# Modulated gated linear-recurrence block followed by a convolutional gated feed-forward network

A Trainium2 kernel in Tile, and a series of changes to it. Each change is traced through the code, then its result is given.

The kernel normalises 1280 tokens in five passes of two row blocks, transposes them on TensorE through the PSUM pool `ps_b`, and scales and shifts each of eight 128-feature blocks with values from `md1`. Every block is then split, block 0 ahead of a loop over k and the others inside it, into a high part `hh[k]` and a low part `hl[k]`, and the loop accumulates the first input projection from them. Ten channel blocks follow with gates and scans, then the output projection, a second normalisation, a convolutional feed-forward network and a final norm. Each tile takes a slot of its pool's tag at its first write and gives it back after its last access. Inside `tc.manual_schedule` the listed engines keep program order, and dependences between engines are turned into semaphore waits.

## The inputs

The reference program's inputs, by name, type and shape:

~~~text
x: float32 [1, 1024, 1024]
c: float32 [1, 1024]
ctx: float32 [1, 256, 1024]
c_ctx: float32 [1024]
mod_w: float32 [1, 1024, 6144]
mod_b: float32 [1, 6144]
ffn_w_up: float32 [1, 1024, 5632]
ffn_conv_w: float32 [1, 3, 3, 5632]
ffn_conv_b: float32 [1, 5632]
ffn_w_down: float32 [1, 2816, 1024]
lru_w_in: float32 [1, 1024, 2560]
lru_conv_w: float32 [1, 4, 1280]
lru_conv_b: float32 [1, 1280]
lru_gate_w: float32 [1, 2, 2, 10, 128, 128]
lru_gate_b: float32 [1, 2, 2, 10, 128]
lru_lambda: float32 [1, 2, 1280]
lru_w_out: float32 [1, 1280, 1024]
hgrn_lb_logits: float32 [1, 2, 1024]
hgrn_w_in: float32 [0, 1024, 5120]
hgrn_norm_w: float32 [0, 128]
hgrn_w_out: float32 [0, 1024, 1024]
ssd_w_in: float32 [0, 1024, 6208]
ssd_conv_w: float32 [0, 4, 4096]
ssd_conv_b: float32 [0, 4096]
ssd_dt_bias: float32 [0, 2, 32]
ssd_a_log: float32 [0, 2, 32]
ssd_d: float32 [0, 32]
ssd_norm_w: float32 [0, 2048]
ssd_w_out: float32 [0, 2048, 1024]
final_norm_w: float32 [1024]
~~~

## The kernel

This version passes the check below.

~~~python
import itertools
from contextlib import ExitStack
import numpy as np
import concourse.bacc as bacc
import concourse.bass as bass
import concourse.tile as tile
from concourse import mybir
from concourse.masks import make_identity
from concourse._compat import with_exitstack
F32 = mybir.dt.float32
F32R = mybir.dt.float32r
AF = mybir.ActivationFunctionType
ALU = mybir.AluOpType
ENG = mybir.EngineType
PSUM = bass.MemoryType.PSUM
NOSYNC = mybir.DependencyInfo(mybir.DependencyClass.NoSync, mybir.DependencyReason.DATA)
P = 128
D = 1024
KD = D // P
CTX = 256
LAT = 1024
NTOK = CTX + LAT
LRU = 1280
NCH = LRU // P
FH = 2816
NF = FH // P
EPS = 1e-6
GW = 64
ROWS = LAT // GW
CHUNKS = ((0, 512), (512, 512), (1024, 256))
ON_PE = {(k, 0) for k in range(8)} | {(0, 1), (1, 1), (2, 1), (7, 1)}
PE_GAPS = {(3, 1): ((0, 0),), (4, 0): ((0, 1),), (4, 1): ((1, 0),)}
PE_NEXT = ((1, 1), (2, 0), (2, 1))
PE_STEPS = ((3, 0), (4, 0), (5, 0), (6, 0), (7, 0), (7, 1))
HF_DVE = {5, 6, 7}
REP = 16
XSPLIT = ((0, 512), (512, 1024), (1024, NTOK))
XLO_POOL = set()
HS_POOL = 0
MRAW = 5
GROUPS = tuple((j, j + 1) for j in range(0, NF, 2))
DOWN_LAST = {40: 3, 41: 1, 42: 2, 43: 3}
ON_ACT = {(9, 0), (9, 1)}
GL_POOL = set(range(2, 20))
C_CW = 0
C_CB = C_CW + 4 * NCH
C_GB = C_CB + NCH
C_LAM = C_GB + 4 * NCH
C_FW = C_LAM + 2 * NCH
C_FB = C_FW + 9 * 2 * NF
C_MB = C_FB + 2 * NF
C_C = C_MB + 6 * KD
NPAR = C_C + 2 * KD
@with_exitstack
def tile_kernel(ctx: ExitStack, tc: tile.TileContext, x, cx, par, mod_b, mod1, mod2, wyx, gw, w_out, w_up, w_down, fw, out):
    nc = tc.nc
    V, S, G, T = nc.vector, nc.scalar, nc.gpsimd, nc.tensor
    act = S.activation
    load = nc.sync.dma_start
    last = [None]
    def ordered(ins):
        if last[0] is not None:
            tc.add_manual_dep(ins.ins, last[0], NOSYNC, reason="table sets")
        last[0] = ins.ins.name
        return ins
    def pool(name, bufs=1, side=None, **kw):
        return tc.alloc_tile_pool(name=name, bufs=bufs, side=side, reuse_waits="tile", **kw)
    def lo_part(eng, lo, src, hi):
        eng.tensor_tensor(lo, src, hi.bitcast(F32), op=ALU.subtract)
    def mm(o, w, r, start, stop):
        T.matmul(o, w, r, start=start, stop=stop)
    const = ctx.enter_context(tc.tile_pool(name="const", bufs=1))
    ident = const.tile([P, P], F32, name="ident")
    make_identity(nc, ident)
    ones = const.tile([P, P], F32, name="ones")
    V.memset(ones, 1.0)
    ones_r = const.tile([P, P], F32R, name="ones_r")
    V.tensor_copy(ones_r, ones)
    pr = const.tile([P, NPAR], F32, name="pr")
    load(pr, par)
    silu_c = const.tile([P, KD, 2], F32, name="silu_c")
    V.tensor_scalar(pr[:, C_MB + KD:C_MB + 2 * KD], pr[:, C_MB + KD:C_MB + 2 * KD], 1.0, None, op0=ALU.add)
    md1 = const.tile([P, KD, 2, 2], F32, name="md1")
    eps = const.tile([P, 1], F32, name="eps")
    V.memset(eps, EPS)
    meps = const.tile([P, 1], F32, name="meps")
    V.memset(meps, -0.5 * EPS)
    stat = const.tile([P, 4, 26], F32, name="stat")
    def rstd_est(ss, nv, rs, src, junk):
        if src is not None:
            act(junk, src, AF.Square, accum_out=ss, scale=D ** -0.5)
        ordered(act(rs, ss, AF.Abs_reciprocal_sqrt, bias=eps))
        act(nv, ss, AF.Identity, bias=meps, scale=-0.5)
    def rstd_step(nv, rs, t):
        V.scalar_tensor_tensor(t, rs, rs, nv, op0=ALU.mult, op1=ALU.mult)
        V.scalar_tensor_tensor(rs, t, 1.5, rs, op0=ALU.add, op1=ALU.mult)
    dr = ctx.enter_context(tc.tile_pool(name="dr", bufs=1, space=bass.MemoryType.DRAM))
    gp = pool("gp", side="right")
    g1 = gp.tile([P, D], F32, name="g1")
    g2 = gp.tile([P, D], F32, name="g2")
    rp = pool("rp", side="right")
    sh2 = rp.tile([P, D], F32, name="sh2")
    sc2 = rp.tile([P, D], F32, name="sc2")
    hp = pool("h", side="right")
    hh, hl = {}, {}
    def h_tile(d, k, name):
        d[k] = hp.tile([P, NTOK], F32R, tag=f"{name}{k}", name=f"{name}{k}")
    def h_place(name):
        return hp.tile([P, NTOK], F32, tag=name, name="ld")[:, :D]
    wp = pool("w")
    ps_x = pool("ps_x", side="right", space=PSUM)
    ps_b = pool("ps_b", bufs=5, space=PSUM)
    def bank():
        return ps_b.tile([P, 512], F32, tag="pb", name="pb")
    def split(raw, lo_eng):
        wh = wp.tile([P, KD, P], F32R, tag="wh", name="wh", bufs=3)
        wl = wp.tile([P, KD, P], F32R, tag="wl", name="wl", bufs=3)
        S.copy(wh, raw)
        lo_part(lo_eng, wl, raw, wh)
        return wh, wl
    def load_weight(n):
        raw = wp.tile([P, KD, P], F32, tag="raw", name="raw", bufs=2)
        load(raw, wyx[n].rearrange("p (k m) -> p k m", k=KD))
        return raw
    def weight(n, lo_eng):
        return split(load_weight(n), lo_eng)
    def k_high(outs, spans, w, k):
        for i, ws in enumerate(w):
            for o, (a, n) in zip(outs, spans):
                mm(o, ws[:, k], hh[k][:, a:a + n], k == 0 and i == 0, False)
    def k_low(outs, spans, w, k):
        for o, (a, n) in zip(outs, spans):
            mm(o, w[0][:, k], hl[k][:, a:a + n], False, k == KD - 1)
    def k_step(outs, spans, w, k):
        wh, wl = w
        for o, (a, n) in zip(outs, spans):
            mm(o, wh[:, k], hh[k][:, a:a + n], k == 0, False)
            mm(o, wh[:, k], hl[k][:, a:a + n], False, False)
        for o, (a, n) in zip(outs, spans):
            mm(o, wl[:, k], hh[k][:, a:a + n], False, k == KD - 1)
    YS = ((CTX, 512), (CTX + 512, 512))
    def x_outs():
        xp = ps_x.tile([P, 1536], F32, tag="xp", name="xp")
        return xp, [xp[:, a:a + n] for a, n in CHUNKS]
    p0 = pool("p0")
    xT = p0.tile([P, KD, NTOK], F32, name="xT")
    def head_load(place, src):
        t = p0.tile([P, D], F32, tag="ld", name="ld", bufs=8) if place is None else h_place(place)
        load(t, src)
        return t
    def x_load(i):
        return head_load({8: "hh7", 9: "hh6"}.get(i), cx[i * P:(i + 1) * P] if i < 2 else x[(i - 2) * P:(i - 1) * P])
    def mod_load(k, s):
        mr[k, s] = head_load(None if s else f"hl{k}", mod1[k, :, s * D:(s + 1) * D])
    def mod_b1(k, s):
        return pr[:, C_MB + s * KD + k:C_MB + s * KD + k + 1]
    def mod_pe(k, s):
        i = 2 * k + s
        pm = pm_all[:, 2 * REP * i:2 * REP * (i + 1)]
        for kk in range(KD):
            mm(pm.rearrange("p (r v) -> p r v", v=2), mr[k, s][:, kk * P:(kk + 1) * P], silu_c[:, kk].unsqueeze(1).to_broadcast([P, REP, 2]), kk == 0, kk == KD - 1)
        pms[k, s] = pm
    def mod_dve(k, s):
        for v, row in enumerate((sh2, sc2)):
            V.scalar_tensor_tensor(junk, mr[k, s], 1.0, row, op0=ALU.mult, op1=ALU.mult, accum_out=md1[:, k, s, v:v + 1])
        V.tensor_scalar(md1[:, k, s], md1[:, k, s], mod_b1(k, s), None, op0=ALU.add)
    def modulate(k):
        for s in range(2):
            if (k, s) in ON_PE:
                act(md1[:, k, s], pms.pop((k, s))[:, :2], AF.Identity, bias=mod_b1(k, s))
        hf = xT[:, k]
        for v, t in ((1, slice(0, CTX)), (0, slice(CTX, NTOK))):
            shift, scale = (md1[:, k, s, v:v + 1] for s in range(2))
            if k in HF_DVE:
                V.tensor_scalar(hf[:, t], hf[:, t], scale, shift, op0=ALU.mult, op1=ALU.add)
            else:
                act(hf[:, t], hf[:, t], AF.Identity, bias=shift, scale=scale)
        if k:
            h_tile(hh, k, "hh")
        last[0] = S.copy(hh[k], hf).ins.name
    def low(k):
        h_tile(hl, k, "hl")
        lo_part(V, hl[k], xT[:, k], hh[k])
    def evac(p):
        for j, pts in zip((2 * p, 2 * p + 1), tps.pop(p)):
            for q, pt in enumerate(pts):
                o, pv = xT[:, 4 * q:4 * q + 4, j * P:(j + 1) * P], pt.rearrange("p (a b) -> p a b", a=4)
                (V.tensor_copy if j % 2 or q else S.copy)(o, pv)
                yield
    mr, pms, tps = {}, {}, {}
    with tc.manual_schedule(engines={ENG.PE, ENG.DVE, ENG.Activation}):
        act(silu_c, pr[:, C_C:].rearrange("p (t k) -> p k t", t=2), AF.Silu)
        act(stat[:, 0, :1], eps, AF.Abs_reciprocal_sqrt)
        xts = [x_load(j) for j in range(NTOK // P)]
        w_x = load_weight(NCH)
        mod_load(0, 0)
        h_tile(hh, 0, "hh")
        bp, _ = x_outs()
        bcs = [bp[:, :512], bp[:, 512:1024], bp[:, 1024:], bank()]
        for i, pb in enumerate(bcs):
            v, q = divmod(i, 2)
            for k in range(4):
                dg = xT[:, i, k * P:(k + 1) * P]
                V.tensor_scalar(dg, ident, silu_c[:, 4 * q + k, v:v + 1], None, op0=ALU.mult)
                mm(pb[:, k * P:(k + 1) * P], ones, dg, True, True)
        pm_all = bank()
        for p in range(5):
            ev = evac(p - 1) if p else iter(())
            ss, nv, rs, tm = (stat[:, j, 2 * p:2 * p + 2] for j in range(4))
            for j in range(2):
                act(hh[0][:, :D], xts[2 * p + j], AF.Square, accum_out=ss[:, j:j + 1], scale=D ** -0.5)
            ordered(act(rs, ss, AF.Abs_reciprocal_sqrt, bias=eps))
            next(ev, None)
            V.tensor_scalar(nv, ss, -0.5, -0.5 * EPS, op0=ALU.mult, op1=ALU.add)
            V.tensor_tensor(tm, rs, rs, op=ALU.mult)
            V.tensor_tensor(tm, tm, nv, op=ALU.mult)
            V.scalar_tensor_tensor(rs, tm, 1.5, rs, op0=ALU.add, op1=ALU.mult)
            tps[p] = []
            for a in range(2):
                j = 2 * p + a
                for block in PE_GAPS.get((p, a), ()):
                    mod_pe(*block)
                xt = xts[j]
                if a:
                    G.tensor_tensor(xt, xt, rs[:, a:a + 1].to_broadcast([P, D]), op=ALU.mult)
                else:
                    V.tensor_scalar(xt, xt, rs[:, a:a + 1], None, op0=ALU.mult)
                pts = [bank(), bank()]
                for k in range(KD):
                    T.transpose(pts[k // 4][:, k % 4 * P:(k % 4 + 1) * P], xt[:, k * P:(k + 1) * P], ident)
                tps[p].append(pts)
                if j < KD:
                    mod_load(j, 1)
                if j + 1 < KD:
                    mod_load(j + 1, 0)
                next(ev, None)
            for _ in ev:
                pass
            if p == 1:
                for i, pb in enumerate(bcs):
                    (S.copy if i < 2 else V.tensor_copy)((sh2, sc2)[i // 2][:, i % 2 * 512:i % 2 * 512 + 512], pb)
        w_y = load_weight(0)
        junk = h_place("hh7")
        w_x = split(w_x, V)
        for _ in evac(4):
            pass
        for block in PE_NEXT:
            mod_pe(*block)
        blocks = iter(PE_STEPS)
        sums = iter([(k, s) for k in range(KD) for s in range(2) if (k, s) not in ON_PE])
        def mod_next():
            block = next(sums, None)
            if block:
                mod_dve(*block)
        mod_next()
        modulate(0)
        low(0)
        xp, xo0 = x_outs()
        y0 = [bank(), bank()]
        ks = iter(range(KD))
        def y_step(n):
            for k in itertools.islice(ks, n):
                k_step(y0[:1], YS[:1], w_y, k)
        for k in range(KD):
            if k + 1 < KD:
                modulate(k + 1)
            mod_next()
            if k == 4:
                w_y = split(w_y, V)
            if k + 1 < KD:
                low(k + 1)
            k_high(xo0, CHUNKS, w_x, k)
            block = next(blocks, None)
            if block:
                mod_pe(*block)
            else:
                y_step(2)
            k_low(xo0, CHUNKS, w_x, k)
        y_step(KD)
        for k in range(KD):
            k_step(y0[1:], YS[1:], w_y, k)
    p0.release()
    gwp = pool("gwp")
    wk = pool("wk")
    mp = pool("mp")
    def mod_steps():
        for n, c in mods:
            acc = mp.tile([P, 512], F32, tag="macc", name="macc")
            G.memset(acc, 0.0)
            cols = n * D + c
            load(acc[0:1], mod_b[:, cols + 2 * D:cols + 2 * D + 512])
            yield
            for kk in range(KD):
                r = mp.tile([P, 512], F32, tag="mraw", name="mraw", bufs=MRAW)
                load(r, mod2[kk * P:(kk + 1) * P, cols:cols + 512])
                V.scalar_tensor_tensor(acc, r, silu_c[:, kk, 0:1], acc, op0=ALU.mult, op1=ALU.add)
                if kk == KD - 1:
                    full.append((n, c, acc))
                yield
    def mod_hi():
        if not full:
            return None
        n, c, acc = full.pop(0)
        ah = mp.tile([P, 512], F32R, tag="mraw", name="mah", bufs=MRAW)
        al = mp.tile([P, 512], F32R, tag="mraw", name="mal", bufs=MRAW)
        S.copy(ah, acc)
        return n, c, acc, ah, al
    def mod_lo(m):
        if m:
            n, c, acc, ah, al = m
            lo_part(V, al, acc, ah)
    def mod_sum(m):
        if not m:
            return None
        n, c, acc, ah, al = m
        pb = bank()
        mm(pb, ones_r, ah, True, False)
        mm(pb, ones_r, al, False, True)
        return n, c, pb
    def mod_done(m):
        if not m:
            return
        n, c, pb = m
        dst = (g1, sh2, sc2, g2)[n]
        V.tensor_scalar(dst[:, c:c + 512], pb, float(n == 2), None, op0=ALU.add)
    full = []
    mods = [(n, c) for n in range(4) for c in (0, 512)]
    rgd = dr.tile([NCH - 2, P, LAT], F32, name="rgd")
    rgd2 = [dr.tile([P, LAT], F32, name=f"rgd{t}") for t in (NCH - 2, NCH - 1)]
    def gate_weight(t):
        raw = wp.tile([P, 4, P], F32, tag="raw", name="raw", bufs=2)
        load(raw, gw[t].rearrange("p (k m) -> p k m", k=4))
        wh = gwp.tile([P, 4, P], F32R, tag="gh", name="gwh")
        wl = gwp.tile([P, 4, P], F32R, tag="gl", name="gwl")
        S.copy(wh, raw)
        lo_part(G, wl, raw, wh)
        return wh, wl
    def y_done(yb):
        gy = wk.tile([P, LAT], F32, tag="gy", name="gy", bufs=2)
        for q in range(2):
            ordered(act(gy[:, q * 512:(q + 1) * 512], yb[q], AF.Gelu_apprx_tanh))
        return gy
    def y_half(yb, q, w):
        for k in range(KD):
            k_step(yb[q:q + 1], YS[q:q + 1], w, k)
    def conv_centre(t, xp):
        xc = wk.tile([P, NTOK], F32, tag="xc", name="xc")
        act(xc, xp[:, :NTOK], AF.Identity, bias=pr[:, C_CB + t:C_CB + t + 1], scale=pr[:, C_CW + t * 4 + 2:C_CW + t * 4 + 3])
        return xc
    def conv_taps(t, xp, xc):
        for tap in (0, 1, 3):
            s = tap - 2
            for a, b in ((0, CTX), (CTX, NTOK)):
                oa, ob = max(a, a - s), min(b, b - s)
                V.scalar_tensor_tensor(xc[:, oa:ob], xp[:, oa + s:ob + s], pr[:, C_CW + t * 4 + tap:C_CW + t * 4 + tap + 1], xc[:, oa:ob], op0=ALU.mult, op1=ALU.add)
    def conv_split(xc):
        xh = wk.tile([P, NTOK], F32R, tag="xh", name="xh")
        xl = wk.tile([P, NTOK], F32R, tag="xl", name="xl")
        for i, (a, b) in enumerate(XSPLIT):
            S.copy(xh[:, a:b], xc[:, a:b])
            lo_part(G if i in XLO_POOL else V, xl[:, a:b], xc[:, a:b], xh[:, a:b])
        return xc, xh, xl
    def gate_mm(xs, w, d, g):
        _, xh, xl = xs
        wh, wl = w
        j = 2 * d + g
        bs = [bank() for _ in CHUNKS]
        for b, (a, n) in zip(bs, CHUNKS):
            mm(b[:, :n], wh[:, j], xh[:, a:a + n], True, False)
            mm(b[:, :n], wh[:, j], xl[:, a:a + n], False, False)
            mm(b[:, :n], wl[:, j], xh[:, a:a + n], False, True)
        return bs
    def gate_sig(t, d, g, bs):
        j = 2 * d + g
        gb = pr[:, C_GB + j * NCH + t:C_GB + j * NCH + t + 1]
        dst = wk.tile([P, NTOK], F32, tag="rb"[g], name="rb"[g], bufs=(3, 2)[g])
        for b, (a, n) in zip(bs, CHUNKS):
            o = dst[:, a:a + n] if g == 0 else b[:, :n]
            ordered(act(o, b[:, :n], AF.Sigmoid, bias=gb))
        return dst
    def gate_mul(dst, bs, xc):
        for b, (a, n) in zip(bs, CHUNKS):
            V.tensor_tensor(dst[:, a:a + n], b[:, :n], xc[:, a:a + n], op=ALU.mult)
    def decay_a(t, d, r, a):
        c = d * NCH + t
        ordered(act(a, r, AF.Exp, scale=sp[:, 4, c:c + 1]))
    def decay_b(t, d, r):
        c = d * NCH + t
        ordered(act(r, r, AF.Tanh, scale=sp[:, 5, c:c + 1]))
    def decay(t, d, r):
        a = wk.tile([P, NTOK], F32, tag="a", name="a", bufs=2)
        decay_a(t, d, r, a)
        decay_b(t, d, r)
        return a
    def recur(d, a, r, b):
        recur_in(a, r, b)
        recur_scan(d, a, b)
    def recur_in(a, r, b):
        V.scalar_tensor_tensor(r, a, 1.0, r, op0=ALU.add, op1=ALU.mult)
        V.tensor_tensor(b, b, r, op=ALU.mult)
    def recur_scan(d, a, b):
        if d == 0:
            V.tensor_tensor_scan(a, a, b, 0.0, op0=ALU.mult, op1=ALU.add)
        else:
            V.tensor_tensor_scan(a[:, CTX - 1::-1], a[:, CTX - 1::-1], b[:, CTX - 1::-1], 0.0, op0=ALU.mult, op1=ALU.add)
            V.tensor_tensor_scan(a[:, NTOK - 1:CTX - 1:-1], a[:, NTOK - 1:CTX - 1:-1], b[:, NTOK - 1:CTX - 1:-1], a[:, 0:1], op0=ALU.mult, op1=ALU.add)
    def both(a_t, r):
        hs = r[:, :LAT]
        V.tensor_tensor(hs, a_t[0][:, CTX:], a_t[1][:, CTX:], op=ALU.add)
        return hs
    def gated(t, hs, gy):
        (G if t < HS_POOL else V).tensor_tensor(hs, hs, gy, op=ALU.mult)
        load(rgd[t] if t < NCH - 2 else rgd2[t - NCH + 2], hs)
    wpairs, wraw = {}, {}
    op = None
    def wo_load(c, m):
        wraw[c, m] = wp.tile([P, 2, 512], F32, tag="raw", name="wor", bufs=2)
        load(wraw[c, m], w_out[2 * m * P:(2 * m + 2) * P, c * 512:(c + 1) * 512].rearrange("(k p) n -> p k n", p=P))
    def wo_split(pl, c, m, lo):
        raw = wraw.pop((c, m))
        wh = pl.tile([P, 2, 512], F32R, tag="wh", name="woh", bufs={id(wp): 3, id(op): 2}[id(pl)])
        wl = pl.tile([P, 2, 512], F32R, tag="wl", name="wol", bufs={id(wp): 3, id(op): 2}[id(pl)])
        S.copy(wh, raw)
        lo_part(lo, wl, raw, wh)
        wpairs[c, m] = wh, wl
    def wo_pair(pl, c, m, lo=G):
        wo_load(c, m)
        wo_split(pl, c, m, lo)
    def rg_load(pl, i, bufs):
        m = NCH if pl is op else NCH - 2
        gh, gl = (pl.tile([P, m, P], F32R, tag=n, name=n, bufs=bufs)[:, :NCH - 2] for n in ("rgh", "rgl"))
        raw = (opa if i == 0 else op if i % 2 else op0).tile([P, NCH - 2, P], F32, tag="rgr", name="rgr")
        load(raw, rgd[:, :, i * P:(i + 1) * P].rearrange("t p n -> p t n"))
        return gh, gl, raw
    def rg_all(i):
        gh = op.tile([P, NCH, P], F32R, tag="rgh", name="rgh", bufs=2)
        gl = op.tile([P, NCH, P], F32R, tag="rgl", name="rgl", bufs=2)
        raw = op.tile([P, NCH - 2, P], F32, tag="rgr", name="rgr")
        r2 = op.tile([P, 2, P], F32, tag="rg2", name="rg2", bufs=2)
        cols = slice(i * P, (i + 1) * P)
        load(raw, rgd[:, :, cols].rearrange("t p n -> p t n"))
        for j in range(2):
            load(r2[:, j], rgd2[j][:, cols])
        rgs[i] = gh, gl, raw, r2
    def rg_split(i):
        gh, gl, raw, r2 = rgs[i]
        S.copy(gh[:, :NCH - 2], raw)
        S.copy(gh[:, NCH - 2:], r2)
        lo_part(V, gl[:, :NCH - 2], raw, gh[:, :NCH - 2])
        lo_part(V, gl[:, NCH - 2:], r2, gh[:, NCH - 2:])
    def out_mm(pb, c, i, ks):
        for k in ks:
            wh, wl = wpairs[c, k // 2]
            if c == 0 and k >= NCH - 2:
                gh, gl = (r[:, i * P:(i + 1) * P] for r in last2[k])
            else:
                gh, gl = (r[:, k] for r in rgs[i][:2])
            mm(pb, gh, wh[:, k % 2], k == 0, False)
            mm(pb, gl, wh[:, k % 2], False, False)
            mm(pb, gh, wl[:, k % 2], False, k == NCH - 1)
    NL = 2 * NCH
    lam = pr[:, C_LAM:C_LAM + NL]
    sp = const.tile([P, 6, NL], F32, name="sp")
    def exp_lambda():
        ordered(act(sp[:, 0], lam, AF.Abs))
        ordered(act(sp[:, 0], sp[:, 0], AF.Exp, scale=-1.0))
    def softplus_lambda():
        V.tensor_scalar(sp[:, 1], sp[:, 0], 2.0, None, op0=ALU.add)
        V.reciprocal(sp[:, 1], sp[:, 1])
        V.tensor_tensor(sp[:, 1], sp[:, 1], sp[:, 0], op=ALU.mult)
        V.tensor_tensor(sp[:, 2], sp[:, 1], sp[:, 1], op=ALU.mult)
        V.memset(sp[:, 3], 1.0 / 19.0)
        for n in (17, 15, 13, 11, 9, 7, 5, 3, 1):
            V.tensor_tensor(sp[:, 3], sp[:, 3], sp[:, 2], op=ALU.mult)
            V.tensor_scalar(sp[:, 3], sp[:, 3], 1.0 / n, None, op0=ALU.add)
        V.scalar_tensor_tensor(sp[:, 3], sp[:, 3], 2.0, sp[:, 1], op0=ALU.mult, op1=ALU.mult)
        V.tensor_scalar(sp[:, 0], lam, -1.0, 0.0, op0=ALU.mult, op1=ALU.max)
        V.tensor_tensor(sp[:, 3], sp[:, 3], sp[:, 0], op=ALU.add)
        V.tensor_scalar(sp[:, 4], sp[:, 3], -8.0, None, op0=ALU.mult)
        V.tensor_scalar(sp[:, 5], sp[:, 3], 4.0, None, op0=ALU.mult)
    with tc.manual_schedule(engines={ENG.PE, ENG.DVE, ENG.Activation, ENG.Pool}):
        exp_lambda()
        xc = conv_centre(0, xp)
        wg = gate_weight(0)
        wx = weight(NCH + 1, G)
        conv_taps(0, xp, xc)
        gy = wk.tile([P, LAT], F32, tag="gy", name="gy", bufs=2)
        ordered(act(gy[:, :512], y0[0], AF.Gelu_apprx_tanh))
        xs = conv_split(xc)
        softplus_lambda()
        ordered(act(gy[:, 512:], y0[1], AF.Gelu_apprx_tanh))
        wy = weight(1, G)
        prev = None
        steps = mod_steps()
        def gate(d, g):
            bs = gate_mm(xs, wg, d, g)
            (r_t, b_t)[g][d] = dst = gate_sig(t, d, g, bs)
            return dst, bs
        def mod(n):
            for _ in range(n):
                next(steps, None)
        for t in range(NCH - 1):
            r_t, b_t = {}, {}
            xp, xo = x_outs()
            ks = iter(range(KD))
            def x_steps(n):
                for _ in range(n):
                    k_step(xo, CHUNKS, wx, next(ks))
            gate(0, 0)
            x_steps(1)
            if prev:
                recur_in(prev[1][0], prev[2][0], prev[3][0])
                recur_scan(0, prev[1][0], prev[3][0])
                mod(1)
            i0 = gate(0, 1)
            mh = mod_hi()
            if prev:
                recur_in(prev[1][1], prev[2][1], prev[3][1])
            gate_mul(*i0, xs[0])
            x_steps(2)
            gate(1, 0)
            if prev:
                recur_scan(1, prev[1][1], prev[3][1])
            mod_lo(mh)
            if prev:
                hs = both(prev[1], prev[2][1])
                gated(prev[0], hs, prev[4])
            x_steps(1)
            i1 = gate(1, 1)
            pm = mod_sum(mh)
            mod(3)
            wg = gate_weight(t + 1)
            wx_next = weight(NCH + t + 2, G) if t < NCH - 2 else wo_pair(wp, 0, 0)
            gate_mul(*i1, xs[0])
            mod_done(pm)
            if t == NCH - 2:
                assert not full and next(steps, 0) == 0
                mp.release()
                opa = pool("opa")
                rg0 = rg_load(opa, 0, 1)
            x_steps(4)
            a_t = {d: wk.tile([P, NTOK], F32, tag="a", name="a", bufs=2) for d in range(2)}
            decay_a(t, 0, r_t[0], a_t[0])
            decay_b(t, 0, r_t[0])
            decay_a(t, 1, r_t[1], a_t[1])
            mod(4)
            xc = conv_centre(t + 1, xp)
            decay_b(t, 1, r_t[1])
            if t == NCH - 2:
                S.copy(rg0[0], rg0[2])
                lo_part(G, rg0[1], rg0[2], rg0[0])
            wy_next = weight(t + 2, G) if t < NCH - 2 else wo_pair(wp, 0, 1)
            conv_taps(t + 1, xp, xc)
            yb = [bank(), bank()]
            for q in range(2):
                y_half(yb, q, wy)
            wx, wy = wx_next, wy_next
            ordered(act(r_t[0], r_t[0], AF.Sqrt))
            mod(1)
            xs = conv_split(xc)
            ordered(act(r_t[1], r_t[1], AF.Sqrt))
            prev = t, a_t, r_t, b_t, gy
            gy = y_done(yb)
        t = NCH - 1
        r_t, b_t = {}, {}
        gate(0, 0)
        recur(0, prev[1][0], prev[2][0], prev[3][0])
        i0 = gate(0, 1)
        gate_mul(*i0, xs[0])
        gate(1, 0)
        recur_in(prev[1][1], prev[2][1], prev[3][1])
        i1 = gate(1, 1)
        hp.release()
        ps_x.release()
        ps_f = pool("ps_f", bufs=3, side="right", space=PSUM)
        op = pool("op", side="right")
        op0 = pool("op0", side="right")
        wo_load(0, 2)
        wo_load(0, 3)
        rgs = {0: rg0, 1: rg_load(op0, 1, 3), 2: rg_load(op0, 2, 3)}
        wo_split(wp, 0, 2, V)
        wo_split(op, 0, 3, V)
        wo_load(0, 4)
        S.copy(rgs[1][0], rgs[1][2])
        S.copy(rgs[2][0], rgs[2][2])
        lo_part(V, rgs[1][1], rgs[1][2], rgs[1][0])
        rgs[3] = rg_load(op0, 3, 3)
        recur_scan(1, prev[1][1], prev[3][1])
        lo_part(V, rgs[2][1], rgs[2][2], rgs[2][0])
        rgs[4] = rg_load(op, 4, 2)
        wo_load(1, 0)
        a_t = [wk.tile([P, NTOK], F32, tag=tag, name="a") for tag in ("xh", "xl")]
        for d in range(2):
            decay_a(t, d, r_t[d], a_t[d])
            decay_b(t, d, r_t[d])
        hs8 = both(prev[1], prev[2][1])
        gated(prev[0], hs8, prev[4])
        pbs = {}
        def first(i):
            pbs[i] = ps_f.tile([P, 512], F32, tag="pb", name="pb") if i in (2, 3, 4) else bank()
            out_mm(pbs[i], 0, i, range(NCH - 2))
        first(0)
        first(1)
        for d in range(2):
            ordered(act(r_t[d], r_t[d], AF.Sqrt))
        gate_mul(*i1, xs[0])
        first(2)
        V.tensor_copy(rgs[3][0], rgs[3][2])
        lo_part(V, rgs[3][1], rgs[3][2], rgs[3][0])
        rgs[5] = rg_load(op, 5, 2)
        last2 = {NCH - 2: [op0.tile([P, LAT], F32R, name=f"r8{n}") for n in "hl"]}
        recur_in(a_t[0], r_t[0], b_t[0])
        recur_scan(0, a_t[0], b_t[0])
        first(3)
        S.copy(rgs[4][0], rgs[4][2])
        S.copy(last2[NCH - 2][0], hs8)
        lo_part(V, rgs[4][1], rgs[4][2], rgs[4][0])
        rgs[6] = rg_load(op0, 6, 3)
        first(4)
        S.copy(rgs[5][0], rgs[5][2])
        lo_part(V, rgs[5][1], rgs[5][2], rgs[5][0])
        rgs[7] = rg_load(op0, 7, 3)
        recur_in(a_t[1], r_t[1], b_t[1])
        lo_part(V, last2[NCH - 2][1], hs8, last2[NCH - 2][0])
        wo_split(op, 0, 4, V)
        wo_load(1, 1)
        first(5)
        recur_scan(1, a_t[1], b_t[1])
        for i in range(6):
            out_mm(pbs[i], 0, i, (NCH - 2,))
        for i in (6, 7):
            S.copy(rgs[i][0], rgs[i][2])
        hs = both(a_t, r_t[1])
        gated(t, hs, gy)
        last2[NCH - 1] = [op0.tile([P, LAT], F32R, tag=n, name=f"r9{n}", bufs=3) for n in ("rgh", "rgl")]
        for q in range(2):
            cols = slice(q * 512, (q + 1) * 512)
            S.copy(last2[NCH - 1][0][:, cols], hs[:, cols])
            lo_part(V, last2[NCH - 1][1][:, cols], hs[:, cols], last2[NCH - 1][0][:, cols])
        for i in range(6):
            out_mm(pbs[i], 0, i, (NCH - 1,))
        for i in (6, 7):
            lo_part(V, rgs[i][1], rgs[i][2], rgs[i][0])
        opa.release()
        wk.release()
        gwp.release()
        x1p = pool("x1")
        x1 = [x1p.tile([P, D], F32, name=f"x1_{i}") for i in range(KD)]
        def x1_load(i):
            load(x1[i], x[i * P:(i + 1) * P])
        def to_gated(i):
            V.tensor_tensor(pbs[i], pbs[i], g1[:, cs], op=ALU.mult)
        def to_x1(i):
            V.tensor_tensor(x1[i][:, cs], pbs[i], x1[i][:, cs], op=ALU.add)
        cs = slice(0, 512)
        for i in range(4):
            x1_load(i)
        rg_all(0)
        for i in range(4, KD):
            x1_load(i)
        for i in range(3):
            to_gated(i)
        to_x1(0)
        to_gated(3)
        to_x1(1)
        for i in (6, 7):
            pbs[i] = bank()
        for m in range(5):
            for i in (6, 7):
                out_mm(pbs[i], 0, i, (2 * m, 2 * m + 1))
            wo_split(wp if m < 3 else op, 1, m, V)
            if m < 3:
                wo_load(1, m + 2)
            if m == 0:
                to_gated(4)
                to_x1(2)
                to_gated(5)
                to_x1(3)
            elif m == 1:
                rg_split(0)
                rg_all(1)
                to_x1(4)
                to_x1(5)
            elif m == 3:
                rg_split(1)
        for i in (6, 7):
            to_gated(i)
            to_x1(i)
        op0.release()
        op1 = pool("op1", side="right")
        tiles = [n for j in range(NF) for n in (j, NF + j)]
        wu = {}
        us = {}
        def up_load(n):
            raw = wp.tile([P, KD, P], F32, tag="raw", name="raw", bufs=2)
            load(raw, w_up[n].rearrange("p (k m) -> p k m", k=KD))
            return raw
        def weight_up(n):
            return split(up_load(n), G)
        def up_psum(pos):
            return (ps_u2 if pos % 3 == 2 else ps_u).tile([P, LAT], F32, tag="u", name="u")
        def up_k(pos, u, q, k):
            wh, wl = wu[tiles[pos]]
            o, s = u[:, q * 512:(q + 1) * 512], slice(q * 512, (q + 1) * 512)
            mm(o, wh[:, k], h2h[:, k, s], k == 0, False)
            mm(o, wh[:, k], h2l[:, k, s], False, False)
            mm(o, wl[:, k], h2h[:, k, s], False, k == KD - 1)
        raw = up_load(tiles[0])
        wu[tiles[0]] = [op1.tile([P, KD, P], F32R, tag=n, name=n) for n in ("wh", "wl")]
        S.copy(wu[tiles[0]][0], raw)
        lo_part(V, wu[tiles[0]][1], raw, wu[tiles[0]][0])
        raw = up_load(tiles[1])
        ps_f.release()
        ps_b.release()
        ps_d = pool("ps_d", bufs=2, space=PSUM)
        ps_u = pool("ps_u", bufs=2, space=PSUM)
        ps_t = pool("ps_t", bufs=2, side="right", space=PSUM)
        h2p = pool("h2")
        h2h = h2p.tile([P, KD, LAT], F32R, name="h2h")
        h2l = h2p.tile([P, KD, LAT], F32R, name="h2l")
        xns, pts = {}, {}
        def turn(i):
            pts[i] = [ps_t.tile([P, 512], F32, tag="pt", name="pt") for q in range(2)]
            for k in range(KD):
                T.transpose(pts[i][k // 4][:, k % 4 * P:(k % 4 + 1) * P], xns[i][:, k * P:(k + 1) * P], ident)
        def h2_part(i, hi):
            for q, pt in enumerate(pts[i]):
                pv = pt.rearrange("p (k n) -> p k n", k=4)
                oh, ol = (t[:, 4 * q:4 * q + 4, i * P:(i + 1) * P] for t in (h2h, h2l))
                if hi:
                    S.copy(oh, pv)
                else:
                    lo_part(V, ol, pv, oh)
        cs = slice(512, D)
        for i in range(KD):
            if i + 2 < KD:
                rg_all(i + 2)
            pbs[i] = ps_d.tile([P, 512], F32, tag="pd", name="pd")
            out_mm(pbs[i], 1, i, range(2))
            if i > 1:
                turn(i - 2)
                h2_part(i - 2, True)
            out_mm(pbs[i], 1, i, range(2, NCH))
            if i > 1:
                h2_part(i - 2, False)
            to_gated(i)
            to_x1(i)
            if i + 2 < KD:
                rg_split(i + 2)
            if i == KD - 1:
                wu[tiles[1]] = split(raw, V)
            xns[i] = op1.tile([P, D], F32, tag="xn", name="xn", bufs=2)
            ss, nv, rs, tm = (stat[:, j, 10 + i:11 + i] for j in range(4))
            rstd_est(ss, nv, rs, x1[i], xns[i])
            rstd_step(nv, rs, tm)
            V.scalar_tensor_tensor(xns[i], x1[i], rs, sc2, op0=ALU.mult, op1=ALU.mult)
            V.tensor_tensor(xns[i], xns[i], sh2, op=ALU.add)
        for p in range(2):
            us[p] = up_psum(p)
        for k in range(3):
            up_k(0, us[0], 0, k)
        turn(KD - 2)
        h2_part(KD - 2, True)
        h2_part(KD - 2, False)
        for k in range(3, KD):
            up_k(0, us[0], 0, k)
        for k in range(KD // 2):
            up_k(1, us[1], 0, k)
        turn(KD - 1)
        h2_part(KD - 1, True)
        h2_part(KD - 1, False)
        for k in range(KD // 2, KD):
            up_k(1, us[1], 0, k)
        for p in range(2):
            for k in range(KD):
                up_k(p, us[p], 1, k)
    op1.release()
    op.release()
    rp.release()
    ps_t.release()
    ps_u2 = pool("ps_u2", side="right", space=PSUM)
    fp = pool("fp", side="right")
    TAPS = [(dy, dx) for dy in (-1, 0, 1) for dx in (-1, 0, 1) if (dy, dx) != (0, 0)]
    def conv2d(pos):
        n = tiles[pos]
        u = us.pop(pos)
        acc = fp.tile([P, LAT], F32, tag="acc", name="acc", bufs=3)
        def w(dy, dx):
            c = C_FW + (3 * (dy + 1) + dx + 1) * 2 * NF + n
            return pr[:, c:c + 1]
        act(acc, u, AF.Identity, bias=pr[:, C_FB + n:C_FB + n + 1], scale=w(0, 0))
        uv = u.rearrange("p (a b) -> p a b", b=GW)
        av = acc.rearrange("p (a b) -> p a b", b=GW)
        for dy, dx in TAPS:
            r0, r1 = max(0, -dy), ROWS - max(0, dy)
            c0, c1 = max(0, -dx), GW - max(0, dx)
            o = av[:, r0:r1, c0:c1]
            V.scalar_tensor_tensor(o, uv[:, r0 + dy:r1 + dy, c0 + dx:c1 + dx], w(dy, dx), o, op0=ALU.mult, op1=ALU.add)
        return acc
    gs, ws = {}, {}
    def down_weight(j, c):
        pl, n, tags = (fp, 512, ("dr", "dh", "dl")) if c is not None else (wp, D, ("raw", "wh", "wl"))
        cs = slice(c * 512, (c + 1) * 512) if c is not None else slice(0, D)
        raw, wh, wl = (pl.tile([P, n], dt, tag=tag, name=tag, bufs=nb)
                       for tag, dt, nb in zip(tags, (F32, F32R, F32R), (2, 4, 4) if c is not None else (2, 3, 3)))
        load(raw, w_down[j * P:(j + 1) * P, cs])
        G.tensor_tensor(raw, raw, g2[:, cs], op=ALU.mult)
        S.copy(wh, raw)
        lo_part(G, wl, raw, wh)
        for q in range(2) if c is None else (c,):
            o = q * 512 if c is None else 0
            ws[j, q] = wh[:, o:o + 512], wl[:, o:o + 512]
    def down(group, i, c, idle_act=False, bank=ps_d):
        pd = bank.tile([P, 512], F32, tag="pd", name="pd")
        ts = slice(i * P, (i + 1) * P)
        for m, j in enumerate(group):
            (wh, wl), (gh, gl) = ws[j, c], gs[j]
            mm(pd, gh[:, ts], wh, m == 0, False)
            mm(pd, gl[:, ts], wh, False, False)
            mm(pd, gh[:, ts], wl, False, m == len(group) - 1)
        xs = x1[i][:, c * 512:(c + 1) * 512]
        if idle_act:
            t = fp.tile([P, 512], F32, tag="dr", name="dt", bufs=2)
            S.copy(t, pd)
            G.tensor_tensor(xs, t, xs, op=ALU.add)
        else:
            V.tensor_tensor(xs, pd, xs, op=ALU.add)
    def prepare(g, c):
        return lambda: [down_weight(j, c) for j in GROUPS[g]]
    NG = len(GROUPS)
    todo = [(0, prepare(0, 0)), (0, prepare(0, 1))]
    for g in range(NG - 1):
        for c in range(2):
            todo += [(1, lambda g=g, i=i, c=c: down(GROUPS[g], i, c, (g, c) in ON_ACT)) for i in range(KD)]
            if g + 1 < NG - 1:
                todo.append((0, prepare(g + 1, c)))
    todo.reverse()
    def down_step(n):
        while n and todo:
            is_product, f = todo.pop()
            f()
            n -= is_product
    for pos in range(len(tiles)):
        n_down = 0 if pos < 5 else DOWN_LAST.get(pos, 4)
        if pos == 4:
            down_step(0)
        if pos > 1:
            us[pos] = up_psum(pos)
            for q in range(2):
                for k in range(KD):
                    up_k(pos, us[pos], q, k)
                    if k % 4 == 3 and n_down:
                        down_step(1)
                        n_down -= 1
        wu.pop(tiles[pos])
        if pos + 2 < len(tiles):
            wu[tiles[pos + 2]] = weight_up(tiles[pos + 2])
        else:
            down_weight(GROUPS[-1][pos + 2 - len(tiles)], None)
        acc = conv2d(pos)
        if pos % 2 == 0:
            aa = acc
        else:
            ordered(act(aa, aa, AF.Silu))
            V.tensor_tensor(aa, aa, acc, op=ALU.mult)
            gh = fp.tile([P, LAT], F32R, tag="gh", name="gh", bufs=4)
            gl = fp.tile([P, LAT], F32R, tag="gl", name="gl", bufs=4)
            S.copy(gh, aa)
            lo_part(G if pos // 2 in GL_POOL else V, gl, aa, gh)
            gs[pos // 2] = gh, gl
    down_step(len(todo))
    fwb = g1
    load(fwb, fw.to_broadcast([P, D]))
    for pl in (ps_u2, ps_u, ps_d):
        pl.release()
    ps_d = pool("ps_e", bufs=8, space=PSUM)
    ordered(act(stat[:, 2, 25:26], eps, AF.Abs_reciprocal_sqrt))
    def rows_sum(i):
        o = fp.tile([P, D], F32, tag="acc", name="o", bufs=3)
        ss, nv, rs = (stat[:, j, 18 + i:19 + i] for j in range(3))
        for c in range(2):
            cs = slice(c * 512, (c + 1) * 512)
            down(GROUPS[-1], i, c, bank=ps_d)
            if i == KD - 1:
                act(o[:, cs], x1[i][:, cs], AF.Square, accum_out=(rs, ss)[c], scale=D ** -0.5)
        if i:
            rows_out(i - 1, os.pop(i - 1))
        if i == KD - 1:
            V.tensor_tensor(ss, ss, rs, op=ALU.add)
            V.tensor_tensor(o[:, :512], x1[i][:, :512], fwb[:, :512], op=ALU.mult)
        rstd_est(ss, nv, rs, x1[i] if i < KD - 1 else None, o)
        os[i] = o
    def rows_out(i, o):
        nv, rs, t = (stat[:, j, 18 + i:19 + i] for j in range(1, 4))
        rstd_step(nv, rs, t)
        rows = out[i * P:(i + 1) * P]
        if i < KD - 1:
            V.scalar_tensor_tensor(o, x1[i], rs, fwb, op0=ALU.mult, op1=ALU.mult)
            load(rows, o)
        else:
            S.mul(o[:, :512], o[:, :512], rs)
            S.dma_start(rows[:, :512], o[:, :512])
            V.scalar_tensor_tensor(o[:, 512:], x1[i][:, 512:], rs, fwb[:, 512:], op0=ALU.mult, op1=ALU.mult)
            load(rows[:, 512:], o[:, 512:])
    with tc.manual_schedule(engines={ENG.PE, ENG.DVE, ENG.Activation}):
        os = {}
        for i in range(KD):
            rows_sum(i)
        rows_out(KD - 1, os.pop(KD - 1))
    ps_d.release()
    for pl in (fp, gp, h2p, x1p, wp):
        pl.release()
def kernel(*, x, c, ctx, c_ctx, mod_w, mod_b, ffn_w_up, ffn_conv_w, ffn_conv_b, ffn_w_down, lru_w_in, lru_conv_w,
           lru_conv_b, lru_gate_w, lru_gate_b, lru_lambda, lru_w_out, final_norm_w, **unused):
    def cols(a):
        return np.asarray(a).reshape(-1, P).T
    def tiles(w):
        n = w.shape[1] // P
        return np.ascontiguousarray(w.reshape(KD, P, n, P).transpose(2, 1, 0, 3).reshape(n, P, KD * P))
    from concourse.bass_utils import run_bass_kernel_spmd
    arr = np.asarray
    mod_w = arr(mod_w)[0]
    par = np.concatenate([
        cols(arr(lru_conv_w)[0].reshape(4, NCH, P).transpose(1, 0, 2)),
        cols(lru_conv_b), cols(lru_gate_b), cols(lru_lambda), cols(ffn_conv_w), cols(ffn_conv_b), cols(mod_b),
        cols(c), cols(c_ctx)], axis=1)
    assert par.shape == (P, NPAR)
    mod1 = np.empty((KD, P, 2, D), np.float32)
    for k in range(KD):
        for s in range(2):
            w = mod_w[:, s * D + k * P:s * D + (k + 1) * P]
            mod1[k, :, s] = w.reshape(KD, P, P).transpose(1, 0, 2).reshape(P, D) if (k, s) in ON_PE else w.T
    gate = arr(lru_gate_w)[0].reshape(4, NCH, P, P).transpose(1, 2, 0, 3).reshape(NCH, P, 4 * P)
    ins = {
        "x": arr(x)[0], "cx": arr(ctx)[0], "par": par, "mod_b": arr(mod_b),
        "mod1": mod1.reshape(KD, P, 2 * D), "mod2": mod_w[:, 2 * D:],
        "wyx": tiles(arr(lru_w_in)[0]), "gw": gate, "w_out": arr(lru_w_out)[0], "w_up": tiles(arr(ffn_w_up)[0]),
        "w_down": arr(ffn_w_down)[0], "fw": arr(final_norm_w).reshape(1, D),
    }
    ins = {k: np.ascontiguousarray(v) for k, v in ins.items()}
    nc = bacc.Bacc("TRN2", target_bir_lowering=False, num_devices=1)
    aps = {k: nc.dram_tensor(f"{k}_dram", v.shape, mybir.dt.from_np(v.dtype), kind="ExternalInput").ap() for k, v in ins.items()}
    out = nc.dram_tensor("out_0_dram", (LAT, D), F32, kind="ExternalOutput").ap()
    with tile.TileContext(nc) as tc:
        tile_kernel(tc, *[aps[k] for k in ins], out)
    nc.finalize()
    r = run_bass_kernel_spmd(nc, [{f"{k}_dram": v for k, v in ins.items()}], core_ids=[0])
    return r.results[0]["out_0_dram"].reshape(1, LAT, D)
~~~

## The check

Each version is built for the chip and then run in the instruction-level simulator with its race detector on. The run must end, and the outputs must be finite and agree with the reference within bounds. A version can fail by a data race (a PSUM bank conflict among them), a semaphore race, a deadlock, NaN or inf, wrong values, a read of memory that it has not written, or a refusal by the build. The simulator fills memory that was never written with NaN and refuses most reads of bytes that still belong to an earlier tile. Tile gives a tile its slot at its first write; tiles of one tag take their slots in the order in which the code first writes them, while other ready work may be reordered; a deadlock over slots is found when the kernel is built.

## Change 1, to the kernel above

~~~diff
--- before.py
+++ after.py
@@ -28,12 +28,12 @@
 GW = 64
 ROWS = LAT // GW
 CHUNKS = ((0, 512), (512, 512), (1024, 256))
-ON_PE = {(k, 0) for k in range(8)} | {(0, 1), (1, 1), (2, 1), (7, 1)}
+ON_PE = {(k, 0) for k in range(8)} | {(0, 1), (1, 1), (2, 1)}
 PE_GAPS = {(3, 1): ((0, 0),), (4, 0): ((0, 1),), (4, 1): ((1, 0),)}
-PE_NEXT = ((1, 1), (2, 0), (2, 1))
-PE_STEPS = ((3, 0), (4, 0), (5, 0), (6, 0), (7, 0), (7, 1))
+PE_NEXT = ((1, 1), (2, 0))
+PE_STEPS = ((2, 1), (3, 0), (4, 0), (5, 0), (6, 0), (7, 0))
 HF_DVE = {5, 6, 7}
-REP = 16
+REP = 32
 XSPLIT = ((0, 512), (512, 1024), (1024, NTOK))
 XLO_POOL = set()
 HS_POOL = 0
@@ -155,19 +155,20 @@
     def mod_b1(k, s):
         return pr[:, C_MB + s * KD + k:C_MB + s * KD + k + 1]
     def mod_pe(k, s):
-        i = 2 * k + s
-        pm = pm_all[:, 2 * REP * i:2 * REP * (i + 1)]
+        if k not in pms:
+            pms[k] = bank().rearrange("p (s r v) -> p s r v", s=8, v=2)
         for kk in range(KD):
-            mm(pm.rearrange("p (r v) -> p r v", v=2), mr[k, s][:, kk * P:(kk + 1) * P], silu_c[:, kk].unsqueeze(1).to_broadcast([P, REP, 2]), kk == 0, kk == KD - 1)
-        pms[k, s] = pm
+            mm(pms[k][:, s], mr[k, s][:, kk * P:(kk + 1) * P], silu_c[:, kk].unsqueeze(1).to_broadcast([P, REP, 2]), kk == 0, kk == KD - 1)
+    def mod_take(k):
+        pm = pms.pop(k)
+        for s in range(2):
+            if (k, s) in ON_PE:
+                act(md1[:, k, s], pm[:, s, 0], AF.Identity, bias=mod_b1(k, s))
     def mod_dve(k, s):
         for v, row in enumerate((sh2, sc2)):
             V.scalar_tensor_tensor(junk, mr[k, s], 1.0, row, op0=ALU.mult, op1=ALU.mult, accum_out=md1[:, k, s, v:v + 1])
         V.tensor_scalar(md1[:, k, s], md1[:, k, s], mod_b1(k, s), None, op0=ALU.add)
     def modulate(k):
-        for s in range(2):
-            if (k, s) in ON_PE:
-                act(md1[:, k, s], pms.pop((k, s))[:, :2], AF.Identity, bias=mod_b1(k, s))
         hf = xT[:, k]
         for v, t in ((1, slice(0, CTX)), (0, slice(CTX, NTOK))):
             shift, scale = (md1[:, k, s, v:v + 1] for s in range(2))
@@ -203,7 +204,6 @@
                 dg = xT[:, i, k * P:(k + 1) * P]
                 V.tensor_scalar(dg, ident, silu_c[:, 4 * q + k, v:v + 1], None, op0=ALU.mult)
                 mm(pb[:, k * P:(k + 1) * P], ones, dg, True, True)
-        pm_all = bank()
         for p in range(5):
             ev = evac(p - 1) if p else iter(())
             ss, nv, rs, tm = (stat[:, j, 2 * p:2 * p + 2] for j in range(4))
@@ -220,6 +220,8 @@
                 j = 2 * p + a
                 for block in PE_GAPS.get((p, a), ()):
                     mod_pe(*block)
+                    if block == (0, 1):
+                        mod_take(0)
                 xt = xts[j]
                 if a:
                     G.tensor_tensor(xt, xt, rs[:, a:a + 1].to_broadcast([P, D]), op=ALU.mult)
@@ -237,15 +239,19 @@
             for _ in ev:
                 pass
             if p == 1:
-                for i, pb in enumerate(bcs):
-                    (S.copy if i < 2 else V.tensor_copy)((sh2, sc2)[i // 2][:, i % 2 * 512:i % 2 * 512 + 512], pb)
+                for i in (3, 2):
+                    V.tensor_copy((sh2, sc2)[i // 2][:, i % 2 * 512:i % 2 * 512 + 512], bcs[i])
         w_y = load_weight(0)
         junk = h_place("hh7")
+        for i in (0, 1):
+            S.copy(sh2[:, i * 512:i * 512 + 512], bcs[i])
         w_x = split(w_x, V)
         for _ in evac(4):
             pass
         for block in PE_NEXT:
             mod_pe(*block)
+            if block == (1, 1):
+                mod_take(1)
         blocks = iter(PE_STEPS)
         sums = iter([(k, s) for k in range(KD) for s in range(2) if (k, s) not in ON_PE])
         def mod_next():
@@ -254,7 +260,6 @@
                 mod_dve(*block)
         mod_next()
         modulate(0)
-        low(0)
         xp, xo0 = x_outs()
         y0 = [bank(), bank()]
         ks = iter(range(KD))
@@ -264,15 +269,15 @@
         for k in range(KD):
             if k + 1 < KD:
                 modulate(k + 1)
+            low(k)
+            if k == 3:
+                w_y = split(w_y, V)
             mod_next()
-            if k == 4:
-                w_y = split(w_y, V)
-            if k + 1 < KD:
-                low(k + 1)
             k_high(xo0, CHUNKS, w_x, k)
             block = next(blocks, None)
             if block:
                 mod_pe(*block)
+                mod_take(block[0])
             else:
                 y_step(2)
             k_low(xo0, CHUNKS, w_x, k)
@@ -712,7 +717,7 @@
         raw = up_load(tiles[1])
         ps_f.release()
         ps_b.release()
-        ps_d = pool("ps_d", bufs=2, space=PSUM)
+        ps_d = pool("ps_d", bufs=2, side="right", space=PSUM)
         ps_u = pool("ps_u", bufs=2, space=PSUM)
         ps_t = pool("ps_t", bufs=2, side="right", space=PSUM)
         h2p = pool("h2")
~~~

The change gives each k its own ps_b bank for the modulation sums, read out by mod_take, moves block (7, 1) to VectorE, shifts the sh2 copies, low(k) and the w_y split, and puts ps_d on the right. Two things are to be checked: whether the five ps_b banks turn over without a circular wait, and whether md1[:, k] is complete before modulate(k) reads it.

`bank()` draws on five slots. At the end of pass 3 they hold two `pts` of j=6, `pms[0]` and two of j=7. In pass 4 `mod_take(0)` follows block (0, 1) and the evacuation of j=6 empties two more, which covers j=8 and `pms[1]`. The two banks of j=9 come from the VectorE evacuation of j=7, which reads only pass 3's transposes. `evac(4)` and `mod_take(1)` then empty all five; later `pms[k]` follow one at a time, and `y0` is first written at k = 6. No freeing read waits on the tile that wants its slot. On the right, `ps_d` still gives 2 + 2 + 4 = 8 banks.

`PE_STEPS` runs `mod_take(2)` to `mod_take(7)` at k = 0 to 5, while `modulate(2)` to `modulate(7)` run at k = 1 to 6. `sums` yields (3, 1) before the loop and (4, 1) to (7, 1) at k = 0 to 3, each before its `modulate`. The start flag for s = 1 clears written-bits, not data, as the Trainium skill's page "PSUM — Partial Sum Buffer" states, so the s = 0 columns survive.

Verdict: it passes the check.

Result: the version passed the check.

## Change 2, on top of change 1

~~~diff
--- before.py
+++ after.py
@@ -28,10 +28,10 @@
 GW = 64
 ROWS = LAT // GW
 CHUNKS = ((0, 512), (512, 512), (1024, 256))
-ON_PE = {(k, 0) for k in range(8)} | {(0, 1), (1, 1), (2, 1)}
+ON_PE = {(k, 0) for k in range(8)} | {(0, 1), (1, 1), (2, 1), (7, 1)}
 PE_GAPS = {(3, 1): ((0, 0),), (4, 0): ((0, 1),), (4, 1): ((1, 0),)}
 PE_NEXT = ((1, 1), (2, 0))
-PE_STEPS = ((2, 1), (3, 0), (4, 0), (5, 0), (6, 0), (7, 0))
+PE_STEPS = ((2, 1), (3, 0), (4, 0), (5, 0), (6, 0), (7, 0), (7, 1))
 HF_DVE = {5, 6, 7}
 REP = 32
 XSPLIT = ((0, 512), (512, 1024), (1024, NTOK))
~~~

The change returns block (7, 1) to ON_PE and appends it to PE_STEPS as a seventh entry after (7, 0). Two things are to be checked: whether every slice of pms[7] that mod_take(7) reads has been written by mod_pe in that same bank, and whether md1[:, 7] holds its final values before modulate(7) reads it.

With `REP = 32`, slice s of `pms[7]` covers 64 columns: 0 to 63 for s = 0 and 64 to 127 for s = 1. `PE_STEPS` hands out (7, 0) at k = 5. `mod_pe(7, 0)` takes a fresh bank and writes only columns 0 to 63, and `mod_take(block[0])` follows at once. Both (7, 0) and (7, 1) are now in `ON_PE`, so `act(md1[:, k, s], pm[:, s, 0], ...)` also reads columns 64 and 65. Every `ps_b` slot was filled across 512 columns by `bcs[3]` or a transpose bank, so those bytes still belong to an earlier `pb` tile, and the read is refused.

`md1[:, 7, 1]` has no other writer, since `sums` now leaves (7, 1) out. `modulate(7)` opens k = 6, ahead of block (7, 1) in that iteration. That block would open a second bank, because `pms.pop(7)` removed the first, and its `mod_take(7)` would read the unwritten s = 0 slice. This second fault lies one iteration later. A chip would scale block 7 with stale numbers.

Verdict: it reads memory that it has not written, or goes out of bounds.

Result: the version read memory that it had not written, or went out of bounds.

~~~text
RuntimeError: Attempt to read data for psum tensor pb_580 (id: 33) accessed memory that's potentially conflicting with
  - pb_412 (line 114, id: 25)
~~~

## Change 3, on top of change 1

~~~diff
--- before.py
+++ after.py
@@ -112,9 +112,10 @@
     ps_b = pool("ps_b", bufs=5, space=PSUM)
     def bank():
         return ps_b.tile([P, 512], F32, tag="pb", name="pb")
+    def split_places():
+        return [wp.tile([P, KD, P], F32R, tag=n, name=n, bufs=3) for n in ("wh", "wl")]
     def split(raw, lo_eng):
-        wh = wp.tile([P, KD, P], F32R, tag="wh", name="wh", bufs=3)
-        wl = wp.tile([P, KD, P], F32R, tag="wl", name="wl", bufs=3)
+        wh, wl = split_places()
         S.copy(wh, raw)
         lo_part(lo_eng, wl, raw, wh)
         return wh, wl
@@ -210,6 +211,11 @@
             for j in range(2):
                 act(hh[0][:, :D], xts[2 * p + j], AF.Square, accum_out=ss[:, j:j + 1], scale=D ** -0.5)
             ordered(act(rs, ss, AF.Abs_reciprocal_sqrt, bias=eps))
+            if p == 4:
+                w_x = w_x, *split_places()
+                S.copy(w_x[1], w_x[0])
+                for i in (0, 1):
+                    S.copy(sh2[:, i * 512:i * 512 + 512], bcs[i])
             next(ev, None)
             V.tensor_scalar(nv, ss, -0.5, -0.5 * EPS, op0=ALU.mult, op1=ALU.add)
             V.tensor_tensor(tm, rs, rs, op=ALU.mult)
@@ -243,15 +249,12 @@
                     V.tensor_copy((sh2, sc2)[i // 2][:, i % 2 * 512:i % 2 * 512 + 512], bcs[i])
         w_y = load_weight(0)
         junk = h_place("hh7")
-        for i in (0, 1):
-            S.copy(sh2[:, i * 512:i * 512 + 512], bcs[i])
-        w_x = split(w_x, V)
+        lo_part(V, w_x[2], w_x[0], w_x[1])
+        w_x = w_x[1:]
         for _ in evac(4):
             pass
         for block in PE_NEXT:
             mod_pe(*block)
-            if block == (1, 1):
-                mod_take(1)
         blocks = iter(PE_STEPS)
         sums = iter([(k, s) for k in range(KD) for s in range(2) if (k, s) not in ON_PE])
         def mod_next():
@@ -260,6 +263,7 @@
                 mod_dve(*block)
         mod_next()
         modulate(0)
+        mod_take(1)
         xp, xo0 = x_outs()
         y0 = [bank(), bank()]
         ks = iter(range(KD))
~~~

The change factors split_places out of split, moves the high-part copy of w_x and the two sh2 copies to the start of pass p == 4, and moves mod_take(1) to after modulate(0). Two things are to be checked: whether the ps_b banks still turn over while pms[1] is held until the later mod_take(1), and whether w_x[1] and w_x[2] are both written before k_high reads them.

After pass 4 the five `ps_b` slots hold the two banks of j=8, `pms[1]` and the two of j=9. Block (1, 1) writes into the bank `pms[1]` already has; only (2, 0) needs a new slot, for `pms[2]`. `evac(4)` empties four: one copy on ScalarE and three on VectorE, all placed before `modulate(0)` and reading only finished transposes. `pms[2]` therefore starts while `pms[1]` is held, two slots of five. ScalarE reaches `mod_take(1)` after `modulate(0)`, and it needs only blocks (1, 0) and (1, 1), which TensorE runs ahead of (2, 0). `modulate(1)` comes later, at k = 0.

`S.copy(w_x[1], w_x[0])` in pass 4 writes the high tile, and `lo_part(V, w_x[2], w_x[0], w_x[1])` after the passes writes the low one. `w_x = w_x[1:]` leaves that pair, and `k_high` first reads it at k = 0. The raw tile stays beside that of `w_y`, two of two `raw` slots. The `sh2` copies read `bp` before `xp` is first written.

Verdict: it passes the check.

Result: the version passed the check.

## Change 4, to the kernel above

~~~diff
--- before.py
+++ after.py
@@ -264,11 +264,10 @@
         for k in range(KD):
             if k + 1 < KD:
                 modulate(k + 1)
+            low(k)
+            if k == 3:
+                w_y = split(w_y, V)
             mod_next()
-            if k == 4:
-                w_y = split(w_y, V)
-            if k + 1 < KD:
-                low(k + 1)
             k_high(xo0, CHUNKS, w_x, k)
             block = next(blocks, None)
             if block:
~~~

The change calls low(k) in the loop in place of low(k + 1), leaves the low(0) call ahead of the loop, and moves the w_y split to k == 3, before mod_next. Two things are to be checked: whether the hl0 slot is free at each first write that low(0) makes, and whether mr[k, 0] has been fully read before low(k) writes to its place hl{k}.

`hp` has one slot for tag `hl0`, and three tiles take it in turn: `mr[0, 0]`, the tile of `low(0)` ahead of the loop, and the tile of `low(k)` at k = 0. `mr[0, 0]` is last read by `mod_pe(0, 0)` in pass 3. The second tile has a single access, its VectorE write, because `hl[0]` names the third tile before `k_low` runs. The third write thus waits on nothing but that earlier VectorE write. It covers all `NTOK` columns from unchanged `xT[:, 0]` and `hh[0]`.

`mr[1, 0]` is read in pass 4 and `mr[2, 0]` in `PE_NEXT`, both before the loop. `mod_pe(3, 0)` to `mod_pe(7, 0)` are the first five entries of `PE_STEPS`, at k = 0 to 4, while `low(3)` to `low(7)` come at k = 3 to 7. `k_low` at k follows `low(k)`, and `w_y`, split at k = 3, is first used by `y_step(2)` at k = 6.

Verdict: it passes the check.

Result: the version passed the check.

## Change 5, on top of change 3

~~~diff
--- before.py
+++ after.py
@@ -263,7 +263,7 @@
                 mod_dve(*block)
         mod_next()
         modulate(0)
-        mod_take(1)
+        low(0)
         xp, xo0 = x_outs()
         y0 = [bank(), bank()]
         ks = iter(range(KD))
~~~

The change puts a low(0) call in place of the mod_take(1) call that follows modulate(0). Two things are to be checked: whether md1[:, 1] is written from pms[1] before modulate(1) reads it, and whether the hl0 slot is free at each first write that low(0) makes.

`md1[:, k, s]` is filled by `mod_take(k)` for blocks in `ON_PE`, and (1, 0) and (1, 1) are both there, so `sums` and `mod_dve` skip them. The remaining calls are `mod_take(0)` after block (0, 1) and `mod_take(block[0])` over `PE_STEPS`, whose first members are 2, 3, 4, 5, 6 and 7. The `PE_NEXT` loop calls only `mod_pe(*block)`. The sums of k = 1 reach `pms[1]` in PSUM and no instruction moves them to `md1[:, 1]`; `md1` has no memset either.

The `hl0` slot passes from `mr[0, 0]`, read in pass 3, to the added `low(0)` and then to `low(k)` at k = 0. The middle tile is only written, by VectorE, so that handover holds.

The loop opens at k = 0 with `modulate(1)`. Its `act(hf[:, t], hf[:, t], AF.Identity, bias=shift, scale=scale)` for the `CTX` columns takes `md1[:, 1, 0, 1:2]` and `md1[:, 1, 1, 1:2]`, bytes never written. A chip would use whatever SBUF held there.

Verdict: it reads memory that it has not written, or goes out of bounds.

Result: the version read memory that it had not written, or went out of bounds.

~~~text
RuntimeError: Attempt to read data for sbuf tensor md1_71 (id: 11) accessed memory that's uninitialized
~~~
